# A change to a kernel

A Trainium2 kernel in Tile for eight cores. Each change is traced through the code before it is run; then its result is given, and at the end why.

## The inputs

From the reference program:

~~~python
D_MODEL = 1024
BATCH = 1
SEQ = 1024
DEPTH = 1
HEAD_DIM = 64
MIX_WIDTH = D_MODEL
A_HEADS = (MIX_WIDTH // 2) // HEAD_DIM
A_KV_HEADS = 2
A_GROUP = A_HEADS // A_KV_HEADS
B_HEADS = (MIX_WIDTH // 2) // HEAD_DIM
WINDOW = 128
BLOCK = 128
D_FF = 4 * D_MODEL
EPS = 1e-6
A_Q_W = A_HEADS * HEAD_DIM
A_KV_W = A_KV_HEADS * HEAD_DIM
B_W = B_HEADS * HEAD_DIM
IN_SPLITS = tuple(np.cumsum([A_Q_W, A_KV_W, A_KV_W, B_W, B_W, B_W]).tolist())
IN_WIDTH = A_Q_W + 2 * A_KV_W + 3 * B_W + B_HEADS
kernel_name = "hybrid_swa_sinks_fox_sqrelu"
_drawn_inputs = setup_float32
def setup_float32(seed: int = 0) -> dict:
    key = jax.random.key(0)
    ks = jax.random.split(key, 14)
    f32 = jnp.float32
    x = jax.random.normal(ks[0], (BATCH, SEQ, D_MODEL), f32)
    attn_norm_g = 1.0 + 0.02 * jax.random.normal(ks[1], (D_MODEL,), f32)
    w_in = jax.random.normal(ks[2], (D_MODEL, IN_WIDTH), f32) * D_MODEL ** -0.5
    b_forget = 2.0 + 0.5 * jax.random.normal(ks[3], (B_HEADS,), f32)
    q_norm_a = 1.0 + 0.02 * jax.random.normal(ks[4], (HEAD_DIM,), f32)
    k_norm_a = 1.0 + 0.02 * jax.random.normal(ks[5], (HEAD_DIM,), f32)
    sink_logits = 0.5 * jax.random.normal(ks[6], (A_HEADS,), f32)
    q_norm_b = 1.0 + 0.02 * jax.random.normal(ks[7], (HEAD_DIM,), f32)
    k_norm_b = 1.0 + 0.02 * jax.random.normal(ks[8], (HEAD_DIM,), f32)
    w_out = jax.random.normal(ks[9], (MIX_WIDTH, D_MODEL), f32) * MIX_WIDTH ** -0.5
    mlp_norm_g = 1.0 + 0.02 * jax.random.normal(ks[10], (D_MODEL,), f32)
    w_up = jax.random.normal(ks[11], (D_MODEL, D_FF), f32) * D_MODEL ** -0.5
    w_down = jax.random.normal(ks[12], (D_FF, D_MODEL), f32) * D_FF ** -0.5
    return {"x": x, "attn_norm_g": attn_norm_g, "w_in": w_in, "b_forget": b_forget,
            "q_norm_a": q_norm_a, "k_norm_a": k_norm_a, "sink_logits": sink_logits,
            "q_norm_b": q_norm_b, "k_norm_b": k_norm_b, "w_out": w_out,
            "mlp_norm_g": mlp_norm_g, "w_up": w_up, "w_down": w_down}
def setup_float32(seed=0):
    import zlib
    import numpy as np
    out = dict(_drawn_inputs(seed))
    spreads = {}
    factors = {'attn_norm_g': 4.898,
     'q_norm_a': 8.0,
     'k_norm_a': 8.0,
     'q_norm_b': 8.0,
     'k_norm_b': 8.0,
     'mlp_norm_g': 8.97,
     'sink_logits': 8.0}
    for name, (base, spread) in spreads.items():
        noise = np.random.default_rng([zlib.crc32(name.encode()), seed]).standard_normal(out[name].shape)
        drawn = base * np.exp(spread * noise) if base else spread * noise
        out[name] = __import__('jax').numpy.asarray(drawn.astype(out[name].dtype))
    for name, factor in factors.items():
        out[name] = (out[name] * factor).astype(out[name].dtype)
    return out
def setup_inputs():
    return {k: jnp.asarray(v).astype(jnp.bfloat16) for k, v in setup_float32(0).items()}
~~~

## The kernel

This version passes the check below.

~~~python
import ml_dtypes
import numpy as np
import concourse.bass as bass
import concourse.tile as tile
from concourse import mybir
from concourse.kernels.custom_comms.operand import DstId, get_peer_info, remote_transfer
from concourse.libnrt import PhysicalAddress, logical_to_physical_core_id
F32 = mybir.dt.float32
BF = mybir.dt.bfloat16
FP = mybir.dt.float16
ALU = mybir.AluOpType
ACT = mybir.ActivationFunctionType
AX = mybir.AxisListType
P = 128
NB = 8
GROUPS = [list(range(8))]
TG = [(0, 3), (3, 8)]
NEG = -1.0e30
EPS = 1e-6
MANUAL = {mybir.EngineType.PE, mybir.EngineType.Activation, mybir.EngineType.DVE, mybir.EngineType.Pool}
def input_shard_spec():
    return {}
def core_on_chip(arm, r):
    lg = arm.logical - arm.logical % 8 + r
    return PhysicalAddress.from_phys(logical_to_physical_core_id(lg, arm.node_id_4), node_id=arm.node_id_4)
def split_mask(mask):
    bits = [1 << b for b in range(16) if mask >> b & 1]
    n = len(bits) // 8
    return [sum(bits[g * n : (g + 1) * n]) for g in range(8)]
def tables():
    q = np.arange(P)[:, None]
    k = np.arange(P)[None, :]
    ident = np.eye(P, dtype=np.float32)
    causal = np.where(k <= q, 0.0, NEG).astype(np.float32)
    tri = (q <= k).astype(np.float32)
    ones = np.ones((P, P), np.float32)
    cst = np.concatenate([ident, causal, causal.T, tri, ones], 1)
    ab = np.zeros((8, P, 4 * P), np.float32)
    for h in range(8):
        s = 2.0 ** -(h + 1)
        diag = np.where(k <= q, -s * (q - k), NEG)
        prev = np.where(k > q, -s * (q + P - k), NEG)
        ab[h] = np.concatenate([prev, diag, prev.T, diag.T], 1)
    return cst.astype(ml_dtypes.bfloat16), ab.astype(ml_dtypes.bfloat16)
def kernel(tc, ins, outs):
    nc = tc.nc
    pid_s = nc.sync.partition_id()
    pid_g = nc.gpsimd.partition_id()
    pid_a = nc.scalar.partition_id()
    cst_np, ab_np = tables()
    cst_d = nc.inline_tensor(cst_np, name="cst_tab")
    ab_d = nc.inline_tensor(ab_np, name="ab_tab")
    x = ins["x"][0]
    w_in = ins["w_in"].rearrange("(c p) e -> p c e", p=P)
    w_out = ins["w_out"]
    w_up = ins["w_up"].rearrange("(c p) e -> p c e", p=P)
    w_down = ins["w_down"].rearrange("(c p) e -> p c e", p=P)
    out = outs[0][0]
    nc.scalar.preload_act_table_set("natural_log_exp_and_others")
    from contextlib import ExitStack
    with ExitStack() as st:
        cp = st.enter_context(tc.sbuf_pool(name="const", bufs=1))
        wp = st.enter_context(tc.sbuf_pool(name="wts", bufs=1))
        sp = st.enter_context(tc.sbuf_pool(name="work", bufs=2))
        ps = st.enter_context(tc.psum_pool(name="ps", bufs=1))
        xlo = wp.tile([P, 4, 1024], BF, name="xlo", tag="xlo")
        xhi = wp.tile([P, 4, 1024], BF, name="xhi", tag="wd1_2")
        xT = [(xlo if i < 4 else xhi)[:, i % 4, :].rearrange("p (c t) -> p c t", c=8) for i in range(NB)]
        sqs = [wp.tile([P, 4, 1024], BF, name=f"sqs{k}", tag=f"wd1_{k}") for k in range(2)]
        x0 = cp.tile([P, 1024], BF, name="x0")
        cst = cp.tile([P, 5 * P], BF, name="cst")
        wraw = wp.tile([P, 8, 512], BF, name="wraw", tag="wd1_3")
        g1r = cp.tile([8, P], BF, name="g1r")
        nc.sync.dma_start(out=x0[:], in_=x[0:P, :])
        nc.scalar.dma_start(out=cst[:, 0:P], in_=cst_d[:, 0:P])
        nc.scalar.dma_start(out=g1r[:], in_=ins["attn_norm_g"].rearrange("(c p) -> c p", p=P))
        wslot = wraw[:, :, 0:384].rearrange("p c (g u e) -> p c g u e", g=3, u=2)
        def wload(eng, pid, c0, g, u):
            col = (768 + 512 * g + pid * 64) if u == 0 else (pid * 64 if g == 0 else 384 + 128 * g + (pid // 4) * 64)
            cs = slice(c0, c0 + 4)
            eng.dma_start(out=wslot[:, cs, g, u, :], in_=w_in[:, cs, bass.ds(col, 64)])
        for c0, g in ((0, 0), (0, 1), (4, 0), (4, 1), (4, 2)):
            wload(nc.sync, pid_s, c0, g, 0)
        for c0, g in ((0, 0), (0, 1), (4, 0), (4, 1)):
            wload(nc.scalar, pid_a, c0, g, 1)
        wload(nc.gpsimd, pid_g, 0, 2, 0)
        wload(nc.gpsimd, pid_g, 0, 2, 1)
        nc.gpsimd.dma_start(out=wraw[:, :, 384:385], in_=w_in[:, :, bass.ds(2304 + pid_g, 1)])
        wload(nc.gpsimd, pid_g, 4, 2, 1)
        nc.sync.dma_start_transpose(out=xT[1], in_=x[P : 2 * P, :])
        sb = cp.tile([P, 2], BF, name="sb")
        for o, n in enumerate(("sink_logits", "b_forget")):
            nc.sync.dma_start(
                out=sb[:, o : o + 1],
                in_=ins[n][bass.ds(pid_s, 1)].rearrange("(o f) -> o f", o=1).broadcast_to([P, 1]),
            )
        gq = cp.tile([P, 4, 64], BF, name="gq")
        for o, n in enumerate(("q_norm_b", "q_norm_a", "k_norm_b", "k_norm_a")):
            nc.gpsimd.dma_start(
                out=gq[:, o, :], in_=ins[n].rearrange("(o f) -> o f", o=1).broadcast_to([P, 64])
            )
        nc.sync.dma_start_transpose(out=xT[2], in_=x[2 * P : 3 * P, :])
        nc.sync.dma_start(out=cst[:, P:], in_=cst_d[:, P:])
        abm = cp.tile([P, 4 * P], BF, name="abm")
        nc.sync.dma_start(out=abm[:], in_=ab_d[bass.ds(pid_s, 1), :, :].rearrange("o p f -> (o p) f"))
        for i in range(3, NB):
            nc.sync.dma_start_transpose(out=xT[i], in_=x[i * P : (i + 1) * P, :])
        g2 = cp.tile([P, 8], BF, name="g2")
        nc.sync.dma_start(out=g2[:], in_=ins["mlp_norm_g"].rearrange("(c p) -> p c", p=P))
        xown = cp.tile([P, 1024], BF, name="xown")
        nc.sync.dma_start(
            out=xown[:],
            in_=x.rearrange("(i r a) d -> r i a d", i=8, r=8)[bass.ds(pid_s, 1)].rearrange("o i a d -> (o i) a d"),
        )
        wo = wp.tile([P, 8, 1024], BF, name="wo")
        for j in range(4):
            for z in range(2):
                nc.sync.dma_start(
                    out=wo[64 * z : 64 * z + 64, 2 * j : 2 * j + 2, :],
                    in_=w_out[z * 512 + j * 128 : z * 512 + (j + 1) * 128, :].rearrange("(r p) e -> p r e", p=64),
                )
        wu = [wp.tile([P, 8, 512], BF, name=f"wu{j}", tag=f"wu{j}") for j in range(8)]
        for j in range(8):
            n = 2 if j < 3 else 1
            for c in range(0, 8, n):
                nc.sync.dma_start(
                    out=wu[j][:, c : c + n, :], in_=w_up[:, c : c + n, j * 512 : (j + 1) * 512]
                )
        wd = [[wp.tile([P, 8, 512], BF, name=f"wd{h}_{j}", tag=f"wd{h}_{j}") for j in range(4)] for h in range(2)]
        def load_wd(h):
            for j in range(4):
                for c in range(8):
                    nc.sync.dma_start(
                        out=wd[h][j][:, c : c + 1, :],
                        in_=w_down[:, j * 8 + c : j * 8 + c + 1, h * 512 : (h + 1) * 512],
                    )
        load_wd(0)
        man = tc.manual_schedule(engines=MANUAL)
        st.enter_context(man)
        epsb = cp.tile([P, 1], F32, name="epsb")
        nc.vector.memset(epsb[:], EPS)
        onesb = cp.tile([P, 1], BF, name="onesb")
        nc.vector.memset(onesb[:], 1.0)
        qkT = cp.tile([P, 4, 1024], FP, name="qkT")
        vab = cp.tile([P, NB, 2, 65], BF, name="vab")
        nc.vector.memset(vab[:, :, :, 64:65], 1.0)
        tsrc = [cp.tile([P, 4, P], FP, name=f"tsrc{i}") for i in range(3)]
        maug = [cp.tile([P, 2, P], FP, name=f"maug{i}") for i in range(2)]
        es = [cp.tile([P, 2], F32, name=f"es{i}") for i in range(2)]
        for i in range(3):
            nc.vector.memset(tsrc[i][:], 0.0)
            nc.vector.memset(tsrc[i][:, 2:4, 64:65], 64.0)
            nc.vector.memset(tsrc[i][:, 0:1, 65:67], 64.0)
        for i in range(2):
            nc.vector.memset(maug[i][:], 0.0)
            nc.vector.memset(es[i][:], 0.0)
        spsum = cp.tile([P, 1], F32, name="spsum")
        nc.vector.memset(spsum[:], 0.0)
        idb = cst[:, 0:P]
        idf = cp.tile([P, P], FP, name="idf")
        nc.vector.tensor_copy(idf[:], idb)
        g1f = cp.tile([P, 8], F32, name="g1f")
        g1p = ps.tile([P, 8], BF, name="g1p", tag="tq")
        nc.tensor.transpose(g1p[:], g1r[:], idb[0:8, 0:8])
        nc.vector.tensor_copy(g1f[:], g1p[:])
        win = cp.tile([P, 8, 385], FP, name="win", tag="win")
        def scale_win(cs):
            for c in cs:
                if c % 4 < 3:
                    nc.vector.tensor_scalar(
                        out=win[:, c, :], in0=wraw[:, c, 0:385], scalar1=g1f[:, c : c + 1], scalar2=None, op0=ALU.mult
                    )
                else:
                    nc.scalar.activation(
                        out=win[:, c, :], in_=wraw[:, c, 0:385], func=ACT.Copy, scale=g1f[:, c : c + 1]
                    )
        recv = [cp.tile([16 * (b - a), 8, P], BF, name=f"recv{g}") for g, (a, b) in enumerate(TG)]
        S = {}
        R = {}
        def T0():
            tp = ps.tile([P, 8, P], BF, name="tp", tag="tp")
            for c in range(8):
                nc.tensor.transpose(tp[:, c, :], x0[:, c * P : (c + 1) * P], idb)
            warm = ps.tile([P, 4, P], BF, name="warm", tag="tq")
            for k in range(40):
                nc.tensor.transpose(warm[:, k % 4, :], idb, idb)
            nc.vector.tensor_copy(xT[0], tp[:])
        def Tsq(i):
            R["sqx", i] = sqx = sqs[i // 4][:, i % 4, :].rearrange("p (c t) -> p c t", c=8)
            (nc.vector if i < 6 else nc.gpsimd).tensor_tensor(out=sqx, in0=xT[i], in1=xT[i], op=ALU.mult)
        def J1(i):
            S[i] = {}
            pj = ps.tile([P, 512], F32, name="pj", tag="tp" if i % 2 else "pj")
            S[i]["pj"] = pj
            for c in range(6):
                nc.tensor.matmul(pj[:, 0:385], xT[i][:, c, :], win[:, c, :], start=(c == 0), stop=False)
        def J2(i):
            sqx, pj = R["sqx", i], S[i]["pj"]
            for c in range(6, 8):
                nc.tensor.matmul(pj[:, 0:385], xT[i][:, c, :], win[:, c, :], start=False, stop=(c == 7))
            for c in range(8):
                nc.tensor.matmul(pj[:, 385:386], sqx[:, c, :], onesb[:], start=(c == 0), stop=(c == 7))
        def N1(i):
            b = S[i]
            b["pjs"] = pj = sp.tile([P, 386], F32, name="pjs")
            nc.scalar.copy(pj[:], b["pj"][:, 0:386])
        def N1b(i):
            b = S[i]
            pj = b["pjs"]
            b["r"] = r = sp.tile([P, 1], F32, name="r")
            nc.scalar.activation(out=r[:], in_=pj[:, 385:386], func=ACT.Ln, scale=1.0 / 1024, bias=epsb[:])
            b["sq"] = sq = sp.tile([P, 256], F32, name="sq", bufs=1)
            nc.scalar.activation(out=sq[:], in_=pj[:, 0:256], func=ACT.Square)
            nc.scalar.activation(out=r[:], in_=r[:], func=ACT.Exp, scale=-0.5)
            b["pg"] = pg = sp.tile([P, 256], F32, name="pg", bufs=1)
            nc.gpsimd.tensor_tensor(out=pg[:], in0=pj[:, 0:256], in1=gain[:], op=ALU.mult)
            if i < 4 or i == 7:
                VB(i)
        def VB(i):
            nc.gpsimd.tensor_scalar(
                out=vab[:, i, :, 0:64], in0=S[i]["pjs"][:, 256:384].rearrange("p (g d) -> p g d", g=2),
                scalar1=S[i]["r"][:], scalar2=None, op0=ALU.mult,
            )
        def A1(i):
            b = S[i]
            b["z"] = z = sp.tile([P, 1], F32, name="z")
            nc.scalar.activation(
                out=z[:], in_=b["pjs"][:, 384:385], func=ACT.Identity, scale=b["r"][:], bias=R["sbf"][:, 1:2]
            )
            yield
            b["a"] = a = sp.tile([P, 1], F32, name="a")
            nc.scalar.activation(out=a[:], in_=z[:], func=ACT.Abs)
            yield
            nc.scalar.activation(out=a[:], in_=a[:], func=ACT.Exp, scale=-1.0)
            yield
            nc.scalar.activation(out=a[:], in_=a[:], func=ACT.Ln, bias=1.0)
        def N2(i):
            b = S[i]
            pj = b["pjs"]
            b["v"] = v = sp.tile([P, 1], F32, name="v")
            nc.vector.tensor_scalar(
                out=v[:], in0=pj[:, 385:386], scalar1=64 * EPS / 1024, scalar2=64 * EPS * EPS,
                op0=ALU.mult, op1=ALU.add,
            )
            yield
            b["rs"] = rs = sp.tile([P, 4], F32, name="rs")
            nc.vector.tensor_reduce(
                out=rs[:], in_=b["sq"][:].rearrange("p (g d) -> p g d", g=4), axis=AX.X, op=ALU.add
            )
        def N3(i):
            b = S[i]
            rs = b["rs"]
            nc.scalar.activation(out=rs[:], in_=rs[:], func=ACT.Ln, bias=b["v"][:])
            nc.scalar.activation(out=rs[:], in_=rs[:], func=ACT.Exp, scale=-0.5)
        def TS(i):
            b = S[i]
            rs = b["rs"]
            nc.vector.tensor_tensor(
                out=tsrc[i % 3][:, :, 0:64],
                in0=b["pg"][:].rearrange("p (g d) -> p g d", g=4),
                in1=rs[:].unsqueeze(2).broadcast_to([P, 4, 64]),
                op=ALU.mult,
            )
        def N5(i):
            b = S[i]
            spl = sp.tile([P, 1], F32, name="spl")
            nc.vector.scalar_tensor_tensor(
                out=spl[:], in0=b["z"][:], scalar=0.0, in1=b["a"][:], op0=ALU.min, op1=ALU.subtract
            )
            yield
            hl = R["hl", i]
            nc.vector.tensor_copy(hl[:, 0:1], spl[:])
            yield
            nc.vector.tensor_tensor(out=hl[:, 1:2], in0=spl[:], in1=hl[:, 0:1], op=ALU.subtract)
            R["spl"] = spl
        def H(i):
            if i < NB - 1:
                spl = R["spl"]
                nc.gpsimd.tensor_tensor(out=spsum[:], in0=spsum[:], in1=spl[:], op=ALU.add)
                R["hl", i + 1] = h2 = sp.tile([P, 4], FP, name="hl", bufs=3)
                nc.gpsimd.tensor_copy(h2[:, 2:3], spsum[:])
                nc.gpsimd.tensor_tensor(out=h2[:, 3:4], in0=spsum[:], in1=h2[:, 2:3], op=ALU.subtract)
        def C(i, own=True):
            hl = R["hl", i]
            R["c1"] = c1 = S[i]["pj"][:, 400:401] if own else R["acc"][:, 130:131]
            nc.tensor.matmul(c1, tri, hl[:, 0:1], start=True, stop=False)
            nc.tensor.matmul(c1, tri, hl[:, 1:2], start=False, stop=(i == 0))
            if i > 0:
                nc.tensor.matmul(c1, ones, hl[:, 2:3], start=False, stop=False)
                nc.tensor.matmul(c1, ones, hl[:, 3:4], start=False, stop=True)
        def CE(i):
            c1 = R["c1"]
            ts = tsrc[i % 3]
            nc.vector.tensor_scalar(
                out=ts[:, 2, 65:66], in0=c1, scalar1=-1.0 / 64, scalar2=None, op0=ALU.mult
            )
            yield
            nc.vector.scalar_tensor_tensor(
                out=ts[:, 2, 66:67], in0=c1, scalar=-1.0 / 64, in1=ts[:, 2, 65:66], op0=ALU.mult, op1=ALU.subtract
            )
        def Q(i):
            ts = tsrc[i % 3]
            S[i]["tq"] = tq = ps.tile([P, 4, P], FP, name="tq", tag="tq")
            for s in range(4):
                nc.tensor.transpose(tq[:, s, :], ts[:, s, :], idf[:])
        def QE(i):
            nc.vector.tensor_copy(qkT[0:67, :, i * P : (i + 1) * P], S[i]["tq"][0:67, :, :])
        def chunks(i):
            lo = 0 if i > 0 else 1
            blks = [("A", s) for s in range(lo, 2)] + [("B", j) for j in range(i + 1)]
            return [blks[a : a + 4] for a in range(0, len(blks), 4)], lo
        def S1(i):
            t0 = slice(i * P, (i + 1) * P)
            chs, lo = chunks(i)
            S[i]["s1"] = []
            for ci, ch in enumerate(chs):
                s = ps.tile([P, 512], F32, name="s", tag="s", bufs=4)
                nA = sum(1 for t, _ in ch if t == "A")
                bl = [j for t, j in ch if t == "B"]
                if nA:
                    a0 = (i - 1 + lo) * P
                    nc.tensor.matmul(s[:, 0 : nA * P], idb, abm[:, lo * P : 2 * P], start=True, stop=False)
                    nc.tensor.matmul(
                        s[:, 0 : nA * P], qkT[0:67, 1, t0], qkT[0:67, 3, a0 : (i + 1) * P], start=False, stop=True
                    )
                if bl:
                    b0, b1 = bl[0], bl[-1]
                    has_d = b1 == i
                    nc.tensor.matmul(
                        s[:, nA * P : (nA + len(bl)) * P], qkT[0:67, 0, t0], qkT[0:67, 2, b0 * P : (b1 + 1) * P],
                        start=True, stop=not has_d,
                    )
                    if has_d:
                        e = nA + len(bl)
                        nc.tensor.matmul(
                            s[:, (e - 1) * P : e * P], idb, cmask[:, 0:P], start=False, stop=True
                        )
                S[i]["s1"].append((s, nA, len(bl)))
        def MAX(i):
            S[i]["mx"] = mx = sp.tile([P, 4], F32, name="mx")
            nb = 0
            for s, nA, nB in S[i]["s1"]:
                if nA == nB:
                    nc.vector.reduce_max(
                        mx[:, 0:2], s[:, 0 : (nA + nB) * P].rearrange("p (g f) -> p g f", g=2), axis=AX.X
                    )
                    nb += 1
                else:
                    if nA:
                        nc.vector.reduce_max(mx[:, 0:1], s[:, 0 : nA * P], axis=AX.X)
                    if nB:
                        nb += 1
                        nc.vector.reduce_max(mx[:, nb : nb + 1], s[:, nA * P : (nA + nB) * P], axis=AX.X)
                S[i]["nb"] = nb
                yield
        def MX(i):
            mx, nb = S[i]["mx"], S[i]["nb"]
            mg = maug[i % 2]
            if nb > 1:
                nc.vector.reduce_max(mx[:, 1:2], mx[:, 1 : nb + 1], axis=AX.X)
            yield
            nc.vector.tensor_scalar(
                out=mg[:, 1, 64:65], in0=mx[:, 0:1], scalar1=R["sbf"][:, 0:1], scalar2=-1.0 / 64, op0=ALU.max, op1=ALU.mult
            )
            yield
            nc.vector.tensor_scalar(
                out=mg[:, 0, 64:65], in0=mx[:, 1:2], scalar1=-1.0 / 64, scalar2=None, op0=ALU.mult
            )
        def ES(i):
            nc.scalar.activation(
                out=es[i % 2][:, 0:1], in_=maug[i % 2][:, 1, 64:65], func=ACT.Exp, scale=64.0, bias=R["sbf"][:, 0:1]
            )
        def M(i, tag="s", bufs=4):
            tm = ps.tile([P, 2, P], FP, name="tm", tag=tag, bufs=bufs)
            for s in range(2):
                nc.tensor.transpose(tm[:, s, :], maug[i % 2][:, s, :], idf[:])
            nc.scalar.copy(qkT[64:65, 0:2, i * P : (i + 1) * P], tm[64:65, :, :])
        def S2(i):
            t0 = slice(i * P, (i + 1) * P)
            chs, lo = chunks(i)
            S[i]["p"] = {}
            S[i]["s2"] = []
            for ci, ch in enumerate(chs):
                if i == 5 and ci == 1:
                    s = ps.tile([P, 4, P], F32, name="s2", tag="acc")
                else:
                    s = ps.tile([P, 4, P], F32, name="s2", tag="s", bufs=4)
                for b, (t, j) in enumerate(ch):
                    if t == "A":
                        kb = i - 1 + j
                        nc.tensor.matmul(
                            s[:, b, :], idb, abm[:, (2 + j) * P : (3 + j) * P], start=True, stop=False
                        )
                        nc.tensor.matmul(
                            s[:, b, :], qkT[0:67, 3, kb * P : (kb + 1) * P], qkT[0:67, 1, t0], start=False, stop=True
                        )
                    else:
                        nc.tensor.matmul(
                            s[:, b, :], qkT[0:67, 2, j * P : (j + 1) * P], qkT[0:67, 0, t0], start=True, stop=(j < i)
                        )
                        if j == i:
                            nc.tensor.matmul(s[:, b, :], idb, cmask[:, P : 2 * P], start=False, stop=True)
                S[i]["s2"].append((s, ch))
        def EXs(i):
            for ci in range(len(S[i]["s2"])):
                EX(i, ci)
                yield
        def EX(i, ci):
            s, ch = S[i]["s2"][ci]
            p = sp.tile([P, 4, P], BF, name="p", bufs=5)
            nc.scalar.activation(out=p[:, 0 : len(ch), :], in_=s[:, 0 : len(ch), :], func=ACT.Exp)
            for b, tj in enumerate(ch):
                S[i]["p"][tj] = p[:, b, :]
        def PV(i):
            lo = 0 if i > 0 else 1
            pt = S[i]["p"]
            S[i]["acc"] = acc = R["acc"][:, 0:130].rearrange("p (g d) -> p g d", g=2)
            for s in range(lo, 2):
                nc.tensor.matmul(acc[:, 0, :], pt["A", s], vab[:, i - 1 + s, 1, :], start=(s == lo), stop=(s == 1))
            for j in range(i + 1):
                nc.tensor.matmul(acc[:, 1, :], pt["B", j], vab[:, j, 0, :], start=(j == 0), stop=(j == i))
        def PN(i):
            acc = S[i]["acc"]
            den = sp.tile([P, 2], F32, name="den")
            nc.vector.tensor_tensor(out=den[:], in0=acc[:, :, 64], in1=es[i % 2][:], op=ALU.add)
            yield
            nc.vector.reciprocal(den[:], den[:])
            yield
            mix = sp.tile([P, 2, 64], BF, name="mix", bufs=8)
            nc.vector.tensor_tensor(
                out=mix[:], in0=acc[:, :, 0:64], in1=den[:].unsqueeze(2).broadcast_to([P, 2, 64]), op=ALU.mult
            )
            S[i] = dict(mix=mix)
        def OPT(g):
            n = 16 * (TG[g][1] - TG[g][0])
            rT = ps.tile([P, 8, n], BF, name="rT", tag="tq")
            for r in range(8):
                nc.tensor.transpose(rT[:, r, :], recv[g][:, r, :], idb[0:n, 0:n])
            mT = sp.tile([P, 8, n], BF, name=f"mT{g}", tag="mT")
            yield
            if g == 0:
                nc.scalar.copy(mT[:], rT[:])
            else:
                nc.vector.tensor_copy(mT[:], rT[:])
            R["mT", g] = mT
            yield
        def OP(g, z, parts, tag, bufs=1, evac=True, mid=False):
            mT = R["mT", g]
            hs = slice(TG[g][0] * 16, TG[g][1] * 16)
            nt = hs.stop - hs.start
            n = 8 // parts
            po = ps.tile([P, n, nt], F32, name="po", tag=tag, bufs=bufs)
            cs = slice(z * n, z * n + n)
            for c in range(n):
                w = slice((z * n + c) * P, (z * n + c + 1) * P)
                nc.tensor.matmul(po[:, c, :], xown[:, w], idb[:, hs], start=True, stop=False)
                for r in range(8):
                    nc.tensor.matmul(po[:, c, :], wo[:, r, w], mT[:, r, :], start=False, stop=(r == 7))
                if mid and 2 * c + 2 == n:
                    yield
            if not evac:
                yield
            nc.vector.tensor_tensor(
                out=R["hT"][:, cs, hs], in0=po[:], in1=R["g2f"][:, cs].unsqueeze(2).broadcast_to([P, n, nt]),
                op=ALU.mult,
            )
            yield
            nc.scalar.copy(R["x1T"][:, cs, hs], po[:])
            nc.scalar.activation(out=R["sqT"][:, cs, hs], in_=po[:], func=ACT.Square)
        def U(g, j, tag, pool=False, bufs=1):
            hs = slice(TG[g][0] * 16, TG[g][1] * 16)
            nt = hs.stop - hs.start
            pu = ps.tile([P, 4, nt], F32, name="pu", tag=tag, bufs=bufs)
            for f in range(4):
                for c in range(8):
                    nc.tensor.matmul(
                        pu[:, f, :], wu[j][:, c, f * P : (f + 1) * P], R["hT"][:, c, hs],
                        start=(c == 0), stop=(c == 7),
                    )
                if f < 3:
                    yield
            rl = sp.tile([P, 4, nt], F32, name="rl", tag="rl", bufs=2)
            nc.scalar.activation(out=rl[:], in_=pu[:], func=ACT.Relu)
            hd = R["hid"][:, j, :, hs]
            if pool:
                nc.gpsimd.tensor_tensor(out=hd, in0=rl[:], in1=rl[:], op=ALU.mult)
            else:
                nc.vector.scalar_tensor_tensor(
                    out=hd, in0=pu[:], scalar=0.0, in1=rl[:], op0=ALU.max, op1=ALU.mult
                )
            yield
        def X1a(h):
            if h == 0:
                R["xt"] = ps.tile([P, 8, P], BF, name="xt", tag="tq")
                R["ssp"] = ps.tile([P, 512], F32, name="ssp", tag="acc")
            for c in range(4 * h, 4 * h + 4):
                nc.tensor.transpose(R["xt"][:, c, :], R["x1T"][:, c, :], idb)
            for c in range(4 * h, 4 * h + 4):
                nc.tensor.matmul(R["ssp"][:, 0:1], R["sqT"][:, c, :], onesb[:], start=(c == 0), stop=(c == 7))
        def X1():
            R["tail"] = tail = wp.tile([P, 8, 1024], BF, name="tail", tag="wo")
            nc.vector.tensor_copy(tail[:, 0, :], R["xt"][:].rearrange("p c d -> p (c d)"))
            r2 = sp.tile([P, 1], F32, name="r2")
            nc.vector.tensor_scalar(
                out=r2[:], in0=R["ssp"][:, 0:1], scalar1=1.0 / 1024, scalar2=EPS, op0=ALU.mult, op1=ALU.add
            )
            nc.vector.reciprocal(r2[:], r2[:])
            R["r2"] = r2
        def send(i):
            mix = S[i]["mix"]
            g = next(k for k, (a, b) in enumerate(TG) if a <= i < b)
            a, b = TG[g]
            cc = R["cc"]
            incs[g] += cc.remote_dma_broadcast_einops(
                recv[g][16 * (i - a) : 16 * (i - a) + 16, :, :],
                mix[:].rearrange("p g d -> p (g d)"),
                remote_sem=cc.sems[g],
                rearrange="R (S a) f -> S a R f",
            )
        def arrive(g):
            cc = R["cc"]
            cc.wait_inc(cc.sems[g], incs[g], acquire=[recv[g][:]])
        def weave(*gens):
            gens = [g for g in gens if g is not None]
            while gens:
                gens = [g for g in gens if next(g, gens) is None]
        utags = ["tp", "pj", "tp", "tq", "pj", "s", "tp", "pj"]
        def U0(j):
            tag = utags[j] if j < 8 else utags[j % 2]
            return U(j // 8, j % 8, tag, pool=j < 3, bufs=4 if tag == "s" else 1)
        if True:
            with ExitStack() as est:
                incs = [0, 0]
                T0()
                Tsq(0)
                scale_win(range(8))
                cmask = cst[:, P : 3 * P]
                tro = cp.tile([P, 2 * P], FP, name="tro")
                tri = tro[:, 0:P]
                ones = tro[:, P : 2 * P]
                R["sbf"] = sbf = cp.tile([P, 2], F32, name="sbf")
                g2f = cp.tile([P, 8], F32, name="g2f")
                gain = cp.tile([P, 256], F32, name="gain")
                nc.gpsimd.memset(gain[:, 128:256], 1.0)
                nc.gpsimd.tensor_tensor(
                    out=gain[:, 0:128].rearrange("p (g d) -> p g d", g=2),
                    in0=gq[:, 0:2, :], in1=gq[:, 2:4, :], op=ALU.mult,
                )
                nc.gpsimd.tensor_scalar(
                    out=gain[:, 0:128], in0=gain[:, 0:128], scalar1=8.0, scalar2=None, op0=ALU.mult
                )
                def banks(tag="acc"):
                    R["acc"] = ps.tile([P, 512], F32, name="acc", tag=tag)
                def quarters():
                    for j in range(16):
                        yield from U0(j)
                fq = quarters()
                def fill(n):
                    for _ in range(n):
                        next(fq)
                R["hl", 0] = sp.tile([P, 4], FP, name="hl", bufs=3)
                ok = lambda i: 0 <= i < NB
                for s in range(NB):
                    if s == 4:
                        cc = R["cc"] = est.enter_context(
                            tc.collective(replica_groups=GROUPS, shared_outs=[r[:] for r in recv], sems=2)
                        )
                    if s == 2:
                        banks()
                        J1(s)
                        J2(s)
                        N3(1)
                        weave(N5(1))
                        H(1)
                    if ok(s - 2):
                        Q(s - 2)
                        QE(s - 2)
                    if 3 <= s < 5:
                        Tsq(s + 3)
                    if ok(s - 1) and s != 2:
                        N3(s - 1)
                    pn = 4 < s < 8
                    weave(N5(s - 1) if ok(s - 1) and s != 2 else None, PN(s - 5) if pn else None)
                    if pn:
                        send(s - 5)
                    if ok(s - 1) and s != 2:
                        H(s - 1)
                    if s > 4:
                        VB(s - 1)
                    if ok(s - 3):
                        ES(s - 3)
                    if ok(s - 1):
                        TS(s - 1)
                    if s != 2:
                        banks()
                        J1(s)
                        if s == 0:
                            Tsq(1)
                            nc.vector.tensor_copy(sbf[:], sb[:])
                            nc.vector.tensor_copy(tro[:], cst[:, 3 * P : 5 * P])
                        J2(s)
                    if ok(s - 3):
                        M(s - 3)
                    if ok(s - 1):
                        C(s - 1, s > 3)
                        weave(CE(s - 1))
                    if s == 1:
                        Tsq(3)
                    if s == 2:
                        Tsq(5)
                    N1(s)
                    N1b(s)
                    if ok(s - 2):
                        S1(s - 2)
                        mx = MAX(s - 2)
                        if s == 7:
                            Q(6)
                            next(mx)
                            QE(6)
                        weave(mx)
                    if ok(s - 3):
                        S2(s - 3)
                    weave(A1(s), EXs(s - 3) if ok(s - 3) else None)
                    weave(MX(s - 2) if ok(s - 2) else None, N2(s))
                    if s == 0:
                        Tsq(2)
                    if s == 1:
                        Tsq(4)
                    if s == 4:
                        nc.vector.tensor_copy(g2f[:], g2[:])
                    if ok(s - 4):
                        PV(s - 4)
                load_wd(1)
                mid = cp.tile([P, 3, 1024], BF, name="mid", tag="win")
                R["hT"] = mid[:, 0, :].rearrange("p (c t) -> p c t", c=8)
                R["x1T"] = mid[:, 1, :].rearrange("p (c t) -> p c t", c=8)
                R["sqT"] = mid[:, 2, :].rearrange("p (c t) -> p c t", c=8)
                R["hid"] = wp.tile([P, 8, 4, P], BF, name="hid", tag="xlo")
                R["g2f"] = g2f
                S1(6)
                arrive(0)
                op0 = OPT(0)
                next(op0)
                banks("pj")
                PV(4)
                N3(7)
                weave(N5(7), PN(3))
                send(3)
                M(5, "tp", 1)
                ES(5)
                next(op0)
                TS(7)
                C(7, False)
                weave(CE(7))
                m6 = MAX(6)
                next(m6)
                S2(5)
                weave(EXs(5))
                Q(7)
                QE(7)
                next(m6)
                oa = OP(0, 0, 2, "tp", evac=False)
                next(oa)
                weave(m6)
                S1(7)
                weave(MX(6))
                next(oa)
                ob = OP(0, 1, 2, "s", 4, evac=False, mid=True)
                next(ob)
                M(6, "tq", 1)
                next(ob)
                m7 = MAX(7)
                next(m7)
                banks("acc")
                PV(5)
                next(m7)
                S2(6)
                next(m7)
                next(ob)
                weave(PN(4))
                send(4)
                weave(oa, EXs(6))
                ES(6)
                weave(MX(7))
                fill(4)
                weave(PN(5))
                send(5)
                M(7, "tq", 1)
                ES(7)
                banks("acc")
                PV(6)
                fill(2)
                S2(7)
                weave(EXs(7), ob)
                weave(PN(6))
                send(6)
                fill(6)
                banks("acc")
                PV(7)
                weave(PN(7))
                send(7)
                arrive(1)
                fill(14)
                weave(OPT(1))
                fill(4)
                weave(OP(1, 0, 2, "s", 4))
                weave(OP(1, 1, 2, "s", 4))
                fill(2)
                X1a(0)
                for j in range(8):
                    fill(4)
                    if j == 1:
                        X1a(1)
                        X1()
            tail = R["tail"]
            every = [wp.tile([P, 2, 8, 256], BF, name=f"every{h}", tag=f"wu{h}") for h in range(2)]
            for e in every:
                nc.gpsimd.memset(e[:], 0.0)
            with tc.collective(replica_groups=GROUPS, shared_outs=[e[:] for e in every], sems=4) as c2:
                for q in range(4):
                    yq = tail[:, 1, q * 256 : (q + 1) * 256]
                    parts = [(0, 256)] if q < 3 else [(0, 128), (128, 256)]
                    for a, b in parts:
                        pd = ps.tile([P, 512], F32, name="pd", tag="s", bufs=4)
                        for fb in range(32):
                            nc.tensor.matmul(
                                pd[:, a:b],
                                R["hid"][:, fb // 4, fb % 4, :],
                                wd[q // 2][fb // 8][:, fb % 8, (q % 2) * 256 + a : (q % 2) * 256 + b],
                                start=(fb == 0), stop=(fb == 31),
                            )
                        nc.vector.scalar_tensor_tensor(
                            out=yq[:, a:b], in0=pd[:, a:b], scalar=R["r2"][:],
                            in1=tail[:, 0, q * 256 + a : q * 256 + b], op0=ALU.mult, op1=ALU.add,
                        )
                    ev = every[q // 2][:, q % 2]
                    for arm in tc.SwitchCoreId([mybir.EngineType.Pool]):
                        rank = arm.logical % 8
                        base = core_on_chip(arm, 0)
                        peer = get_peer_info(arm.pa, base)
                        masks = split_mask(peer.peer_dma_mask)
                        c2.remote_dma_fused([
                            remote_transfer(
                                dst_ids=[DstId(rid=peer.peer_routing_id, pnc=peer.peer_pid)],
                                dma_engine_mask=masks[i],
                                remote_sem=c2.sems[q].sem,
                                src=yq[16 * i : 16 * i + 16, :],
                                dst=ev[16 * rank : 16 * rank + 16, i, :],
                            )
                            for i in range(8)
                        ])
                        if rank == 0:
                            n = 0
                            for r in range(8):
                                n += bin(get_peer_info(core_on_chip(arm, r), base).peer_dma_mask).count("1")
                            c2.wait_inc(c2.sems[q], n, acquire=[ev])
        ov = out.rearrange("(i p) d -> p i d", i=8)
        for q in range(4):
            nc.sync.dma_start(out=ov[:, :, q * 256 : (q + 1) * 256], in_=every[q // 2][:, q % 2])
~~~

## The check

Each version is built for the chip and then run in the instruction-level simulator with its race detector on. The run must end, and the outputs must be finite and agree with the reference within bounds. A version can fail by a data race, a semaphore race, a deadlock, NaN or inf, wrong values, a read of memory that it has not written, or a refusal by the build. The simulator fills memory that was never written with NaN and refuses most reads of bytes that still belong to an earlier tile. Tile gives a tile its slot at its first write; tiles of one tag take their slots in the order in which the code first writes them, while other ready work may be reordered; a deadlock over slots is found when the kernel is built.

## Change 1, to the kernel above

~~~diff
--- before.py
+++ after.py
@@ -524,9 +524,9 @@
             gens = [g for g in gens if g is not None]
             while gens:
                 gens = [g for g in gens if next(g, gens) is None]
-        utags = ["tp", "pj", "tp", "tq", "pj", "s", "tp", "pj"]
+        utags = ["tp", "acc", "tp", "tq", "tp", "s", "acc", "pj"]
         def U0(j):
-            tag = utags[j] if j < 8 else utags[j % 2]
+            tag = utags[j] if j < 8 else ("tp", "pj")[j % 2]
             return U(j // 8, j % 8, tag, pool=j < 3, bufs=4 if tag == "s" else 1)
         if True:
             with ExitStack() as est:
@@ -641,12 +641,12 @@
                 arrive(0)
                 op0 = OPT(0)
                 next(op0)
+                N3(7)
+                M(5, "tp", 1)
                 banks("pj")
                 PV(4)
-                N3(7)
                 weave(N5(7), PN(3))
                 send(3)
-                M(5, "tp", 1)
                 ES(5)
                 next(op0)
                 TS(7)
@@ -677,29 +677,29 @@
                 S2(6)
                 next(m7)
                 next(ob)
-                weave(PN(4))
+                weave(PN(4), MX(7))
                 send(4)
                 weave(oa, EXs(6))
                 ES(6)
-                weave(MX(7))
                 fill(4)
                 weave(PN(5))
                 send(5)
                 M(7, "tq", 1)
                 ES(7)
-                banks("acc")
+                banks("pj")
                 PV(6)
                 fill(2)
                 S2(7)
-                weave(EXs(7), ob)
+                weave(EXs(7))
                 weave(PN(6))
                 send(6)
                 fill(6)
-                banks("acc")
+                banks("pj")
                 PV(7)
                 weave(PN(7))
                 send(7)
                 arrive(1)
+                weave(ob)
                 fill(14)
                 weave(OPT(1))
                 fill(4)
~~~

### Trace

1. Hunks in order.
 - Hunk 1: `utags` becomes `["tp","acc","tp","tq","tp","s","acc","pj"]`. `U0(1)` moves pj→acc, `U0(4)` pj→tp, `U0(6)` tp→acc. For j ≥ 8 the pair `("tp","pj")[j % 2]` equals the old `utags[0]`, `utags[1]`.
 - Hunk 2: `N3(7)` and `M(5, "tp", 1)` move ahead of `banks("pj")` and `PV(4)`. Touched: bank tp, `maug[1]`, `qkT` row 64.
 - Hunk 3a: `MX(7)` moves up and is woven with `PN(4)`. Touched: `maug[1]`, `mx`.
 - Hunk 3b: `PV(6)` and `PV(7)` accumulate in tag pj instead of acc.
 - Hunk 3c: the rest of `ob` moves from beside `EXs(7)` to after `arrive(1)`. One "s" bank is held longer; `x1T` and `sqT` are written later.

 The PSUM tags are tp, pj, tq, acc (one slot each) and s (four): eight banks, before and after.

2. Hunk 2, slot tp. Can the transposes of `M(5)` obtain it? The previous tp tile is the `pj` of `J1(7)` (odd i). Its reader is `N1(7)`, `nc.scalar.copy(pj[:], b["pj"][:, 0:386])`, issued in trip s=7. `C(7, False)` writes `R["acc"][:, 130:131]`, not that tile. ACT reaches `N1(7)` well before `M(5)`'s copy, so the slot frees. The next tp tile is `oa`'s `po`, and the copy out of `tm` is already ahead of it on ACT.

3. Hunk 2, data. `M(5)` transposes `maug[1]`, written by `MX(5)` in trip s=7. It writes `qkT[64:65, 0:2, 640:768]`. `S1(5)`, which must see zeros in that row of slots 0 and 1, also ran in s=7, so its reads are traced first and Tile orders the write behind them. `S2(5)` reads the row later. `N3(7)` needs `v` and `rs` from `N2(7)`, issued at the end of s=7, and nothing moved past it on DVE. `ES(5)` still follows `PN(3)`, which reads `es[1]`. The move is clean.

4. First `banks("pj")`. The previous pj tile is from `J1(6)`, read by `N1(6)` and by `CE(6)` through `S[6]["pj"][:, 400:401]`, both done by s=7. `PV(4)` and then `C(7, False)` write this tile. The Trainium skill's PSUM page says `first_mm` clears the bits of a whole bank on the written quadrants, not the data. `PV(4)`'s groups are closed before `C(7)` starts, so no open sum is lost.

5. Hunk 3a. `MX(7)` needs `S[7]["nb"]` and all of `mx`. `chunks(7)` gives 10 blocks, hence 3 chunks: the first has nA=nB=2 and writes `mx[:, 0:2]`, the others write columns 2 and 3. `next(m7)` occurs three times, all before `weave(PN(4), MX(7))`, and `nb`=3 is set ahead of the third yield. So `mx[:, 1:4]` is full.

 Does the early write to `maug[1]` destroy something? Its earlier readers are `M(5)` and `ES(5)`, both traced before. The later readers `M(7)` and `ES(7)` want the new value. `M(6)` and `ES(6)` use `maug[0]`. Both woven generators run on DVE over disjoint tiles. `PN(4)` reads `es[0]` before `ES(6)` overwrites it.

6. Hunk 3b with hunk 1, bank acc by hand. Tiles in order:
 - the s=7 accumulator, read by `PN(3)`;
 - `S2(5)` chunk 1, read by `EXs(5)`;
 - `banks("acc")` for `PV(5)`, read by `PN(5)`;
 - `U0(1)`, begun by `fill(2)` and finished in `fill(6)`;
 - `U0(6)`, begun in `fill(14)`;
 - `ssp` in `X1a(0)`.

 `weave(PN(5))` comes before `fill(2)`, so `U0(1)` has no wait on a later instruction. `U0(1)`'s relu is its only reader (`pool=j < 3`), issued in `fill(6)`. `U0(6)` gets f0 and f1 in `fill(14)` (3: four nexts, 4: four, 5: four, 6: two). Its f2, f3 and evacuation fall in the following `fill(4)`, before `X1a(0)`.

7. Bank pj in order: `PV(4)`/`C(7)`, read by `CE(7)` and `PN(4)`; `PV(6)`, read by `PN(6)`; `PV(7)`, read by `PN(7)`; `U0(7)`; `U0(9)` and onwards. `PN(4)` precedes the second `banks("pj")`, and `weave(PN(6))` precedes the third. `U0(7)` starts in the `fill(4)` after `OPT(1)`, behind `PN(7)`; `fill(2)` ends it. Had `U0(1)` kept pj, it would straddle `PV(6)`; it went to acc. No cycle here.

8. Banks tp and tq. tp: `M(5)`, `oa`'s `po`, `U0(0)`, `U0(2)`, `U0(4)`, `U0(8)`, `U0(10)`, `U0(12)`, `U0(14)`. `weave(oa, EXs(6))` finishes `oa`'s ACT reads before `fill(4)` begins `U0(0)`. `fill(6)` gives `U0(1)` its last two nexts and `U0(2)` all four. `U0(4)` runs wholly inside `fill(14)`. tq: `rT` of `OPT(0)`, `Q(7)`, `M(6)`, `M(7)`, `U0(3)`, `rT` of `OPT(1)`, `xt`, each evacuated before the next.

9. Hunk 3c, the real suspicion: does the held "s" bank starve `S2(7)`? `ob`'s `po` has its DVE read in the third `next(ob)`, but the ACT copy and Square now come after `EXs(7)`. Between them, "s" is taken only by the three tiles of `S2(6)` and the three of `S2(7)`.
 - When `S2(6)` starts, `ob` holds one slot and `S1(7)` the other three, freed by `m7`'s three reductions. The third reduction comes after `S2(6)` in code, but it is on DVE and depends on `S1(7)` alone.
 - `S2(7)` needs three slots. `EXs(6)` empties exactly three while `ob` keeps the fourth: 3+1=4.

 Would a fixed rotation hand `S2(7)` chunk 0 the bank of `ob`? It would then wait for ACT work queued behind `EX(7, 0)`. The old `weave(EXs(7), ob)` also put `EX(7, 0)` ahead of `ob`'s reads, so rotation would have hung the passing version at that tile; slots are therefore taken as they come free. `U0(5)`, the next "s" user, is in `fill(14)`, after `weave(ob)`.

10. Does late `ob` leave a reader unfed? `hT` for z=1 was written by the third `next(ob)`, before the first `fill(4)`, so `U0(0)` reads all eight c. `x1T` and `sqT` are first read in `X1a(0)`, far after `weave(ob)`. `arrive(1)` depends on sends, whose `mix` tiles come from `PN`, and none of them depends on `ob`. Which queue `wait_inc` occupies is not printed, yet `ob`'s remainder is needed by none of those sends on any core.

11. Tile `p` (bufs=5): `EXs(7)` wants three. `PV(5)` and `PV(6)` precede `S2(7)` on PE and release what they read; that order is unchanged. Operands: `U` in acc takes 4×48×4=768 bytes, within a 2 KiB bank. Pool touches only `rl` and `hid`, in SBUF. Semaphore counts `incs` are still summed before `arrive(1)`.

12. Weighing: no slot cycle, stale read, lost accumulation or unfed operand was found. The riskiest spot is the "s" bank held by `ob` across `S2(7)`, closed by `weave(oa, EXs(6))`, which frees the three slots `S2(7)` needs. A pass is forecast; a slot deadlock is what would contradict it.

Verdict before the run: it passes the check (chance of passing: 90 in 100).

### Result

The version passed the check.

## Why change 1 passed

A near version deadlocked:

~~~text
concourse.bass_interp.DeadlockException: Deadlock detected!
Tile pu_1790 (needed by I-1791, InstMatmult from kernel.py::476) is waiting for a slot of tag 'acc' of pool 'ps' (bufs=1); all of that tag's slots are held by ssp_1745.
Tile every1_2056 (needed by I-2058, InstMemset from kernel.py::718) is waiting for a slot of tag 'wu1' of pool 'wts' (bufs=1); all of that tag's slots are held by wu1_169.
If the tiles on a line above must be live at the same time, raise bufs= for their tag or give some of them another tag.
Core 0, ins I-1792, InstMatmult from kernel.py::476 deadlocked waiting for instruction I-1791, InstMatmult from kernel.py::476 to start in instruction I-1792
[cut]
~~~

From that version to this one:

~~~diff
--- before.py
+++ after.py
@@ -527,5 +527,5 @@
         utags = ["tp", "acc", "tp", "tq", "tp", "s", "acc", "pj"]
         def U0(j):
-            tag = utags[j] if j < 8 else utags[j % 2]
+            tag = utags[j] if j < 8 else ("tp", "pj")[j % 2]
             return U(j // 8, j % 8, tag, pool=j < 3, bufs=4 if tag == "s" else 1)
         if True:
~~~

The place that could most easily have broken is bank `acc` after `ssp`. `X1a(0)` starts the group `ssp` with `start=(c == 0)` in the only `acc` slot. In the loop `for j in range(8)`, the first `fill(4)` emits `U0(8)` and the second `U0(9)`; only then come `X1a(1)`, which finishes the group, and `X1()`, which reads it. `U0(9)` is therefore placed inside the lifetime of `ssp`.

The line `else ("tp", "pj")[j % 2]` gives `U0(9)` tag pj. That slot's last tile is `U0(7)`, whose evacuation is issued in the `fill(2)` before `X1a(0)`.

The near version kept `utags[j % 2]` while `utags[1]` had become `"acc"`. Its message says `pu_1790` waits for `acc`, held by `ssp_1745`; by the code this is `U0(9)`, the first `acc` user after `ssp`. In the manual PE order its matmuls precede the matmuls of `X1a(1)`, and without those `ssp` is never released. The line with `every1_2056` likely follows, since `U0(9)` reads `wu[1]`.

The deciding rule, one slot per `bufs=1` tag held until its last accessor, comes from the message and the code.

On a chip. No chip run of this version is shown, and a pass in the simulator leaves that open.

The trace in hindsight. The forecast was right, but the line that decides the case was passed over lightly. Step 1 says the new pair "equals the old `utags[0]`, `utags[1]`" and step 7 puts `U0(9)` on pj; step 6 ends its acc list at `ssp`. No step says that `U0(9)` stands between `X1a(0)` and `X1a(1)`, and step 12 ranks the "s" bank as the riskiest spot.

A false remark, step 7: `U0(1)` on pj "would straddle PV(6)". `PV(6)` is issued before the `fill(2)` that begins `U0(1)`, so the unit would lie between `PV(6)` and `PV(7)`. Step 9 also misplaces `S2(6)`: its three tiles are written before the third `next(ob)`, not between `ob`'s DVE read and its ACT reads; the count 3+1=4 for `S2(7)` stands.

Step 9 inferred the slot choice from the earlier pass; this pass agrees. Step 10's open queue for `wait_inc` is settled: by default it executes nothing.

To carry over. When a list of PSUM tags is reordered, recheck every other index into that list, and see whether a single-slot tag then falls to a tile written between the two halves of an accumulation that holds that slot.
